# A change to a kernel

A Trainium2 kernel in raw Bass. Each change is traced through the code before it is run; then its result is given, and at the end why.

## The inputs

From the reference program:

~~~python
D_MODEL = 1024
BATCH = 1
SEQ = 256
DEPTH = 1
ATTN_HEADS = 8
HEAD_DIM = D_MODEL // 16
ATTN_WIDTH = ATTN_HEADS * HEAD_DIM
ROPE_DIM = HEAD_DIM // 4
ROPE_THETA = 500000.0
MOBA_BLOCK = 256
MOBA_TOP_K = 3
QUERY_CHUNK = 64
POOL_WINDOWS = (2, 4, 8, 16)
POOL_GROUPS = len(POOL_WINDOWS)
POOL_WIDTH = D_MODEL // 2
POOL_GROUP_DIM = POOL_WIDTH // POOL_GROUPS
N_BRANCHES = 2
IN_WIDTH = 3 * ATTN_WIDTH + POOL_WIDTH + N_BRANCHES * D_MODEL
D_FF = 2816
CONV_WIDTH = 3
EPS = 1e-6
NEG_INF = -1e30
DEPTH_2 = 2
MLA_HEADS = 8
MLA_NOPE = 64
MLA_ROPE = 32
MLA_V = 64
Q_LORA = 384
KV_LORA = 256
ROPE_BASE = 10000.0
DSA_HEADS = 8
DSA_DIM = 64
IDX_HEADS = 8
IDX_DIM = 32
TOPK_MAX = 256
D_MIX = MLA_HEADS * MLA_V + DSA_HEADS * DSA_DIM
N_EXPERTS = 16
N_GROUPS = 4
EXPERTS_PER_GROUP = N_EXPERTS // N_GROUPS
TOP_K_EXPERTS = 2
GROUP_SCORE_K = 2
D_FF_EXPERT = 512
ALPHA = (2.0 * DEPTH_2) ** 0.25
BETA = (8.0 * DEPTH_2) ** -0.25
Q_BLOCK = 128
LN_EPS = 1e-5
RMS_EPS = 1e-6
def setup_inputs(seed=0):
    out = dict(first_inputs(seed))
    for name, value in second_inputs(seed + 1).items():
        if name != "x":
            out[name + "_2"] = value
    return out
def setup_inputs(seed=0):
    import zlib
    import numpy as np
    out = dict(_drawn_inputs(seed))
    spreads = {}
    factors = {'norm_mix_g': 3.395,
     'q_norm_g': 8.0,
     'k_norm_g': 8.0,
     'norm_ffn_g': 2.992,
     'conv_b': 3.099,
     'q_norm_g_2': 8.0,
     'kv_norm_g_2': 8.0,
     'router_bias_2': 4.12}
    for name, (base, spread) in spreads.items():
        noise = np.random.default_rng([zlib.crc32(name.encode()), seed]).standard_normal(out[name].shape)
        drawn = base * np.exp(spread * noise) if base else spread * noise
        out[name] = __import__('jax').numpy.asarray(drawn.astype(out[name].dtype))
    for name, factor in factors.items():
        out[name] = (out[name] * factor).astype(out[name].dtype)
    return out
~~~

## The kernel

This version passes the check below. Parts that the changes do not touch are left out, as marked.

~~~python
from contextlib import ExitStack
import numpy as np
import concourse.bass as bass
from concourse import mybir
F32 = mybir.dt.float32
F32R = mybir.dt.float32r
BF16 = mybir.dt.bfloat16
ACT = mybir.ActivationFunctionType
ALU = mybir.AluOpType
AX = mybir.AxisListType
P = 128
SEQ, D = 256, 1024
HALVES = SEQ // P
DC = D // P
# ... lines 15 to 26 left out
QC, KVC = Q_LORA // P, KV_LORA // P
ROPE2 = KR // 2
MLA_D = HD + KR
IDX_HEADS, IDX_D = 8, 32
# ... lines 31 to 40 left out
EXPERTS, EGROUPS, EPG, TOP_E = 16, 4, 4, 2
SLOTS = 64
# ... lines 43 to 49 left out
N_FIRST, N_GAINS, N_CONV, N_TABLES, N_ROUTER = 7, 2, 2, 3, 2
TAKEN = -3e38
X_CHUNKS = "p (q c) -> p c q"
RING = 3
SLAB = 2048
# ... lines 55 to 76 left out
C_SIN2 = C_COS2 + HALVES * ROPE2
C_TRI = C_SIN2 + HALVES * ROPE2
C_BEFORE = C_TRI + EPG * EPG
C_ONE = C_BEFORE + P
# ... lines 81 to 87 stand in the diff
V_BG = V_G1 + DC
V_G2 = V_BG + 2 * DC
V_PS = V_G2 + DC
V_QA = V_PS + GROUPS
V_KVA = V_QA + LAYERS * QC
V_N = V_KVA + LAYERS * KVC
SEMAPHORES = """x_in first_in gains_in conv_in tables_in router_in ln_in out_stored
# ... lines 95 to 101 left out
 gated ab_summed half_out left_out heads_turned heads_high heads_low x_updated
 scores logits bias_ready probs flipped probs_turned weighted sums_inverted heads_saved
 acc_closed tap2 tap1 taps_g taps_v silu_done act_ready act_hi act_lo
 in_saved0 in_saved1 qup_saved0 qup_saved1 kv_saved0 kv_saved1 pads_zero
# ... lines 106 to 112 stand in the diff
MOE_COUNTS |= {f"moe_{name}": EXPERTS for name in """silu_done act_gated turned turned_copied map_ready out_high out_ready scattered""".split()}
SEMAPHORES += list(MOE_COUNTS)
SEMAPHORES += """late_own late_in late_hot late_gathered late_xg late_raised late_silu late_gated
 late_turned late_act late_map late_lowered late_high late_out""".split()
def constants():
    c = np.zeros((P, C_N), np.float32)
    c[:, C_ID:C_ID + P] = np.eye(P)
    t = np.arange(SEQ)
    for half in range(HALVES):
        q = half * P + np.arange(P)
        at = half * SEQ
        c[:, C_MASK + at:C_MASK + at + SEQ] = np.where(t[None, :] <= q[:, None], 0.0, NEG)
        c[:, C_DIST + at:C_DIST + at + SEQ] = t[None, :] - q[:, None]
        for g, w in enumerate(POOL_WINDOWS):
            s = q
            inside = (s[:, None] <= t[None, :]) & (s[:, None] > t[None, :] - w)
            band = inside / np.minimum(t + 1.0, w)[None, :] - (s[:, None] == t[None, :])
            at = C_BAND + (g * HALVES + half) * SEQ
            c[:, at:at + SEQ] = band
        for n, theta, ccos, csin in ((ROPE1, 500000.0, C_COS1, C_SIN1), (ROPE2, 10000.0, C_COS2, C_SIN2)):
            inv = (np.float32(theta) ** (-np.arange(n, dtype=np.float32) / np.float32(n))).astype(np.float32)
            ang = q.astype(np.float32)[:, None] * inv[None, :]
            c[:, ccos + half * n:ccos + (half + 1) * n] = np.cos(ang)
            c[:, csin + half * n:csin + (half + 1) * n] = np.sin(ang)
    for e in range(EPG):
        for j in range(e):
            c[:, C_TRI + e * EPG + j] = 1.0
    c[:, C_BEFORE:C_ONE] = np.arange(P)[:, None] < np.arange(P)[None, :]
# ... lines 141 to 148 stand in the diff
        self.eng, self.sems, self.count = eng, sems, {}
    def next(self, name, k=1):
        self.count[name] = self.count.get(name, 0) + k
        self.eng.wait_ge(self.sems[name], self.count[name])
    def skip(self, name, k=1):
        self.count[name] = self.count.get(name, 0) + k
# ... lines 155 to 157 left out
def build(nc, A, out):
    ctx = ExitStack()
    with ctx:
        def sb(name, shape, dt=F32):
            return ctx.enter_context(nc.sbuf_tensor(name, shape, dt))
        S = {name: ctx.enter_context(nc.semaphore(name)) for name in SEMAPHORES}
        bank = [ctx.enter_context(nc.psum_tensor(f"bank{i}", [P, 512], F32)) for i in range(8)]
        const = sb("const", [P, C_KEPT])
        vec = sb("vec", [P, V_N])
        conv = sb("conv", [P, TAPS + 1, 2 * FFC])
        router_w = sb("router_w", [P, DC, EXPERTS])
# ... lines 169 to 174 left out
        raw = sb("raw", [P, RING, SLAB])
# ... lines 176 to 178 left out
        with nc.sbuf_tensor("marks", [P, P + 2], BF16) as marks, \
                nc.sbuf_tensor("picked", [P, HALVES * EXPERTS], BF16) as picked:
            pass
        value = sb("value", [P, HALVES, WIDTH])
        with nc.sbuf_tensor("q_r", [P, SLAB], F32R) as q_r, nc.sbuf_tensor("k_r", [P, SLAB], F32R) as k_r:
# ... lines 184 to 186 left out
        one_hot = sb("one_hot", [P, 2, HALVES, EPG, SLOTS], F32R)
        slot_gate = sb("slot_gate", [P, 2])
        rounds = sb("rounds", [P, 1], mybir.dt.int32)
        with nc.sbuf_tensor("attention_slot", [P, SLAB], F32) as attention_slot:
            pass
        logit = sb("logit", [P, 2, SEQ])
# ... lines 193 to 201 left out
        route = sb("route", [P, 8, HALVES * EXPERTS])
        with nc.sbuf_tensor("hi", [P, RING, SLAB], F32R) as hi, \
                nc.sbuf_tensor("lo", [P, RING, SLAB], F32R) as lo, \
# ... lines 205 to 211 stand in the diff
        expert_out = sb("expert_out", [P, 2, 512], F32R)
        slot_to_token = sb("slot_to_token", [P, 2, SEQ], F32R)
        act_t = sb("act_t", [P, 2, FFE // P, SLOTS])
        hot_gate = sb("hot_gate", [P, 2, HALVES, P])
        ident = const[:, C_ID:C_ID + P]
        mask = const[:, C_MASK:C_DIST].rearrange("p (a t) -> p a t", a=HALVES)
        dist = const[:, C_DIST:C_COS1].rearrange("p (a t) -> p a t", a=HALVES)
        before, one = marks[:, 0:P], marks[:, P:P + 1]
        def table(at, n):
            return const[:, at:at + HALVES * n].rearrange("p (a n) -> p a n", a=HALVES)
        cos1, sin1 = table(C_COS1, ROPE1), table(C_SIN1, ROPE1)
        cos2, sin2 = table(C_COS2, ROPE2), table(C_SIN2, ROPE2)
        tri = const[:, C_TRI:C_BEFORE].rearrange("p (e j) -> p e j", e=EPG)
# ... lines 225 to 247 left out
        place = route[:, 3, :]
        def row_chunks(part, half, i):
            return x_rows[:, part, half, 512 * i:512 * (i + 1)].rearrange("p (c q) -> p c q", q=P)
        def x_chunks(half, i):
            return x[:, half, :].rearrange(X_CHUNKS, c=DC)[:, 4 * i:4 * i + 4, :]
        def act_out(t):
            return t.rearrange("s (c p) -> s p c", c=FFE // P)
        def by_slab(t):
# ... lines 256 to 263 stand in the diff
        gain_banks = [bank[0:2], [bank[3], bank[2]]]
        biased, rank = route[:, 3, :], route[:, 5, :]
        TIE = [P, HALVES * EGROUPS, EPG, EPG]
        def slab_of(tile, n, k):
            return lambda width: tile[:, n % RING, 0:k * width].rearrange("p (k n) -> p k n", k=k)
        moe_slots = [wide_b[:]] + [raw[:, i, :] for i in range(RING)]
        moe_slots += [moe_w[:, RING * part + i, :] for i in (2, 0, 1) for part in range(2)]
        moe_slots += [q_t[:].rearrange("p h t -> p (h t)"), k_t[:].rearrange("p h t -> p (h t)")]
        moe_slots += [xn[:].rearrange("p a n -> p (a n)"), flat[:, 2 * FFE:2 * FFE + SLAB], wide_a[:]]
        moe_slots += [attention_slot[:]]
        RAW_SLOT, RING_SLOT, XN_SLOT = 1, 1 + RING, 12
# ... lines 275 to 279 left out
        def high(n):
            return q_r[:] if apart_from_ring(n) else hi[:, n % RING, :]
        def low(n):
            return k_r[:] if apart_from_ring(n) else lo[:, n % RING, :]
# ... lines 284 to 289 left out
        def wait_raw(eng, n, j=None, per=0):
            eng.wait_ge(S[f"raw_in{n % RING}"], 16 * count(n // RING + 1, j, per // RING))
        def wait_slot(eng, name, n, j=None, per=0):
            if (j is not None or n >= RING) and not apart_from_ring(n):
                eng.wait_ge(S[name], count(n - RING + 1, j, per))
        def moe_wait(eng, layer, name, n):
            eng.wait_ge(S[name], layer * MOE_COUNTS[name] + n)
        def further_rounds(eng, layer):
            eng.wait_ge(S["rounds_known"], layer + 1)
# ... lines 299 to 331 left out
        def _(sp):
            def load(n, src, j=None, per=0):
                k, width = src.shape[1], src.shape[2]
                if j is not None or n >= RING:
                    sp.wait_ge(S["lo_done"], count(n - RING + 1, j, per))
                dst = raw[:, n % RING, 0:k * width].rearrange("p (k n) -> p k n", k=k)
                sp.dma_start(dst, src).then_inc(S[f"raw_in{n % RING}"], 16)
# ... lines 339 to 368 left out
            for layer in range(LAYERS):
# ... lines 370 to 385 left out
                def moe_load(m, src):
# ... lines 387 to 395 left out
                    elif m < MOE_SLOTS:
                        sp.wait_ge(S["router_logits"], layer + 1)
# ... lines 398 to 427 left out
        def _(pool):
# ... lines 429 to 432 left out
            nc.gpsimd.memset(one_hot[:].bitcast(F32), 0.0).then_inc(S["fills_set"], 1)
# ... lines 434 to 439 left out
            def rotate(x1, x2, tmp, shape):
# ... lines 441 to 444 left out
                nc.gpsimd.tensor_tensor(x1, tmp(0), tmp(1), ALU.subtract).then_inc(S["rope_summed"], 1)
# ... lines 446 to 452 left out
            pool.dma_start(router_w[:], A["router_w_2"].rearrange("(k p) e -> p k e", p=P)).then_inc(S["router_in"], 16)
            pool.dma_start(router_b[:], A["router_bias_2"].partition_broadcast(P)).then_inc(S["router_in"], 16)
# ... lines 455 to 457 left out
            for layer in range(LAYERS):
# ... lines 459 to 491 left out
                w.skip("rope_summed", 2)
                w.next("turned_a", 8)
                load_ln(A["ln1_g_2"][layer], A["ln1_b_2"][layer])
                for n in range(layer_base(layer) + L_O, layer_base(layer) + L_O + 4):
                    wait_slab(pool, "lo_done", n - 1)
                    wait_slab(pool, "hi_done", n)
                    for i in range(4):
                        part = slice(512 * i, 512 * (i + 1))
                        ins = nc.gpsimd.tensor_tensor(low(n)[:, part], raw[:, n % RING, part],
                                                      high(n)[:, part].bitcast(F32), ALU.subtract)
                    ins.then_inc(S["lo_done"], 1)
                pool.wait_ge(S["weighted"], 2 * HEADS * (2 * layer + 2))
                nc.gpsimd.tensor_copy(marks[:, 0:P + 1], const[:, C_BEFORE:C_ONE + 1]).then_inc(S["marks_made"], 1)
                for i in range(HALVES):
                    root(1, i)
                pool.wait_ge(S["ln_done"], 2 * HALVES * layer + HALVES)
                w.next("compared", 2)
                nc.gpsimd.tensor_tensor(route_pairs[1], route_pairs[1], tri.unsqueeze(1).broadcast_to(TIE), ALU.mult)\
# ... lines 510 to 515 stand in the diff
                for i in range(HALVES):
                    root(1, i)
        @block.scalar
        def _(act):
            w = Waits(act, S)
            split = [0]
            def split_hi(n, j=None, per=0, size=SLAB):
                wait_raw(act, n, j, per)
                wait_slot(act, "slab_used", n, j, per)
                nc.scalar.copy(high(n)[:, 0:size], raw[:, n % RING, 0:size]).then_inc(S["hi_done"], 1)
            def split_quarter(n, i):
# ... lines 527 to 529 left out
                part = slice(512 * i, 512 * (i + 1))
                ins = nc.scalar.copy(high(n)[:, part], raw[:, n % RING, part])
                if i == 3:
                    ins.then_inc(S["hi_done"], 1)
                    split[0] += 1
            def splits_to(n):
                while split[0] <= min(n, S_END - 1):
                    m = split[0]
                    short = (m - S_BLOCK2) % PER_LAYER if m >= S_BLOCK2 else -1
                    size = {L_IN_C: DC * (IN2 - D - 512), L_UK: 1024, L_UV: 1024}.get(short, SLAB)
                    size = 3 * 4 * MLA_D if short in (L_QUP, L_QUP + 1) else size
                    split_hi(m, size=size)
                    split[0] += 1
# ... lines 543 to 558 left out
            def table_params():
                act.dma_start(const[:, C_MASK:C_KEPT], A["constants"][:, C_MASK:C_KEPT]).then_inc(S["tables_in"], 16)
# ... lines 561 to 573 left out
            def feature_major(chunks, gain=None, low=False, to=xs):
                for b in range(0, chunks, 2):
                    k = min(2, chunks - b)
                    w.next("fm_turned")
                    src = fm_bank(fm[0], low)[:, 0:k * SEQ].rearrange("p (c t) -> p c t", c=k)
                    if gain is None:
                        nc.scalar.copy(to[:, b:b + k, 0:SEQ], src).then_inc(S["fm_hi"], 1)
                    else:
                        for c in range(k):
                            nc.scalar.activation(xs[:, b + c, 0:SEQ], src[:, c, :], ACT.Copy,
                                                 scale=vec[:, gain(b + c):gain(b + c) + 1]).then_inc(S["fm_hi"], 1)
                    fm[0] += 1
# ... lines 586 to 610 left out
            def save_half(n, name, saves):
                wait_slab(act, "slab_used", n)
                for dst, src in saves:
                    nc.scalar.copy(dst, src).then_inc(S[name], 1)
# ... lines 615 to 618 left out
            nc.scalar.copy(vec[:], bank[0][:, 0:V_N]).then_inc(S["params_copied"], 1)
# ... lines 620 to 668 left out
            for g in range(GROUPS):
                nc.scalar.activation(xs[:, 4 + g, 0:SEQ], bank[6 + g // 2][:, (g % 2) * SEQ:(g % 2 + 1) * SEQ],
                                     ACT.Copy, scale=vec[:, V_PS + g:V_PS + g + 1]).then_inc(S["mixed_hi"], 1)
# ... lines 672 to 677 left out
            for i in range(4):
                w.next("ab_summed")
                nc.scalar.copy(xs[:, 2 * i:2 * i + 2, 0:SEQ], mix[:, 2 * i:2 * i + 2, :]).then_inc(S["mixed_hi"], 1)
# ... lines 681 to 685 left out
            def ffn_step(n, par, j, jj=None):
# ... lines 687 to 689 left out
                for side in (0, 1):
# ... lines 691 to 695 left out
                    for c in range(2):
                        at = j * 2 + side * FFC + c
                        nc.scalar.activation(y[:, side, c, :], bank[side][:, c * SEQ:(c + 1) * SEQ], ACT.Identity,
                                             bias=conv[:, TAPS, bass.ds(at, 1)],
                                             scale=conv[:, 2, bass.ds(at, 1)]).then_inc(S["tap2"], 1)
# ... lines 701 to 703 left out
                nc.scalar.copy(act_s[:, par, :, 0:SEQ], y[:, 1, :, :]).then_inc(S["act_hi"], 1)
# ... lines 705 to 708 left out
            split[0] = S_BLOCK2
            splits_to(S_BLOCK2 + L_IN + 1)
            earlier = None
            for layer in range(LAYERS):
                b = layer_base(layer)
                feature_major(DC)
# ... lines 715 to 725 left out
                w.skip("in_saved0", 1)
                w.skip("in_saved1", 3)
                splits_to(b + L_QUP + 1)
                save_half(b + L_IN_B + 1, "in_saved0", [(proj[:, 0, D:D + 512], bank[4][:])])
                def turned_b(at):
                    act.wait_ge(S["turned_b"], 6 * layer + at + 1)
                    nc.scalar.copy(sparse_t[:, 2 * TURN_B[at]:2 * TURN_B[at] + 2, :],
                                   bank[6][:].rearrange("p (c t) -> p c t", c=2)).then_inc(S["copied_even"], 1)
                def idx_relu(i):
# ... lines 735 to 737 left out
                    nc.scalar.activation(logit[:, i % 2, 0:keys], bank[6 + i % 2][:, 0:keys], ACT.Relu,
                                         scale=IDX_D ** -0.5).then_inc(S["idx_relu"], 1)
# ... lines 740 to 743 left out
                feature_major(QC + KVC, lambda c: V_QA + QC * layer + c if c < QC else V_KVA + KVC * layer + c - QC,
# ... lines 745 to 761 left out
                for i in range(4):
                    w.next("turned_a")
                    nc.scalar.copy(q_t[:, 2 * i:2 * i + 2, :], bank[4 + 2 * (i % 2)][:].rearrange("p (c t) -> p c t", c=2))\
# ... lines 765 to 772 stand in the diff
                    nc.scalar.copy(dst, src).then_inc(S["heads_high"], 1)
                def heads_beside(i):
                    if i in (1, 2):
                        heads_high(i - 1)
# ... lines 777 to 782 left out
                def rows_high(half):
                    act.wait_ge(S["ln_done"], 2 * HALVES * layer + 1 + half)
                    for i in range(2):
                        nc.scalar.copy(row_chunks(0, half, i), x_chunks(half, i)).then_inc(S["rows_hi"], 1)
# ... lines 787 to 800 stand in the diff
                                   from_[:].rearrange("p (c e s) -> p e c s", c=2, e=EPG)).then_inc(S["moe_xg_ready"], 1)
                def silu(e):
                    moe_wait(act, layer, "moe_used", first_pair(e) + 4)
                    if e:
                        moe_wait(act, layer, "moe_act_gated", e)
                    nc.scalar.activation(silu_e, bank[e % 2][0:SLOTS, :], ACT.Silu).then_inc(S["moe_silu_done"], 1)
                def turned_copied(e):
                    moe_wait(act, layer, "moe_turned", e + 1)
                    nc.scalar.copy(act_t[:, e % 2], bank[3][:, 0:SEQ].rearrange("p (c s) -> p c s", s=SLOTS))\
                        .then_inc(S["moe_turned_copied"], 1)
                def out_copied(e):
# ... lines 812 to 815 left out
                    nc.scalar.activation(expert_out[:, 0, :], bank[2][:], ACT.Copy, scale=slot_gate[:, e % 2:e % 2 + 1])\
# ... lines 817 to 830 left out
                split[0] = b + PER_LAYER
                splits_to(b + PER_LAYER)
                out_copied(EXPERTS - 1)
                def late_expert(e, t):
                    act.wait_ge(S["late_gathered"], t + 1)
                    nc.scalar.copy(xg[:, 0, 0], bank[0][:].rearrange("p (c s) -> p c s", c=DC)).then_inc(S["late_xg"], 1)
# ... lines 837 to 839 left out
                    nc.scalar.copy(act_t[:, 0], bank[3][:, 0:SEQ].rearrange("p (c s) -> p c s", s=SLOTS))\
# ... lines 841 to 843 left out
                    nc.scalar.activation(expert_out[:, 0, :], bank[2][:], ACT.Copy, scale=slot_gate[:, 0:1])\
# ... lines 845 to 851 left out
        def _(dve):
            w = Waits(dve, S)
            split = [0]
            tt = nc.vector.tensor_tensor
            def split_lo(n, j=None, per=0, size=SLAB):
                wait_slab(dve, "hi_done", n, j, per)
                tt(low(n)[:, 0:size], raw[:, n % RING, 0:size], high(n)[:, 0:size].bitcast(F32),
                   ALU.subtract).then_inc(S["lo_done"], 1)
# ... lines 860 to 876 left out
            def feature_major(chunks, gain=None, low=False, to=xs):
                for b in range(0, chunks, 2):
                    k = min(2, chunks - b)
                    w.next("fm_hi", 1 if gain is None else k)
                    src = fm_bank(fm[0], low)[:, 0:k * SEQ].rearrange("p (c t) -> p c t", c=k)
                    if gain is None:
                        tt(to[:, b:b + k, SEQ:2 * SEQ], src, to[:, b:b + k, 0:SEQ].bitcast(F32), ALU.subtract)\
                            .then_inc(S["fm_lo"], 1)
                    else:
                        for c in range(k):
                            ins = nc.vector.scalar_tensor_tensor(
                                out=xs[:, b + c, SEQ:2 * SEQ], in0=src[:, c, :],
                                scalar=vec[:, gain(b + c):gain(b + c) + 1],
                                in1=xs[:, b + c, 0:SEQ].bitcast(F32), op0=ALU.mult, op1=ALU.subtract)
                        ins.then_inc(S["fm_lo"], 1)
                    fm[0] += 1
            def rotate(x1, x2, c, s, tmp, shape, step="rope"):
                c, s = (t.unsqueeze(2).broadcast_to(shape) for t in (c, s))
                for dst, a, t in ((0, x1, c), (1, x2, s), (2, x2, c), (3, x1, s)):
                    tt(tmp(dst), a, t, ALU.mult).then_inc(S["rope_products"], 1)
                w.next("rope_products", 4)
                tt(x1, tmp(0), tmp(1), ALU.subtract).then_inc(S["rope_summed"], 1)
                tt(x2, tmp(2), tmp(3), ALU.add).then_inc(S["rope_summed"], 1)
# ... lines 900 to 943 left out
            def router():
                def step(ins):
                    ins.then_inc(S["router_step"], 1)
# ... lines 947 to 952 left out
                dve.wait_ge(S["router_in"], 16 * N_ROUTER)
# ... lines 954 to 960 left out
                tt(route_pairs[1], other, own, ALU.is_equal).then_inc(S["compared"], 1)
                tt(route_pairs[0], other, own, ALU.is_gt).then_inc(S["compared"], 1)
                two = [P, n_groups, 2, 2]
                sums = route[:, 6:8, :].rearrange("p i n -> p (i n)")[:, 0:6 * n_groups].rearrange("p (g s) -> p g s", s=6)
                tt(sums[:, :, 0:4].rearrange("p g (i j) -> p g i j", i=2), v[:, :, 0:2].unsqueeze(3).broadcast_to(two),
                   v[:, :, 2:4].unsqueeze(2).broadcast_to(two), ALU.add).then_inc(S["router_step"], 1)
                tt(sums[:, :, 4:6], v[:, :, 0:EPG:2], v[:, :, 1:EPG:2], ALU.add).then_inc(S["router_step"], 1)
# ... lines 968 to 985 left out
                nc.vector.scalar_tensor_tensor(out=by_group(picked[:]), in0=by_group(rank), scalar=TOP_E - 0.5,
                                               in1=is_top.unsqueeze(2).broadcast_to([P, n_groups, EPG]),
                                               op0=ALU.is_lt, op1=ALU.mult).then_inc(S["chosen"], 1)
            def counted_place():
                w.next("chosen")
                nc.vector.tensor_scalar(route[:, 4, :], picked[:], -ELSEWHERE, ELSEWHERE, ALU.mult, ALU.add)\
                    .then_inc(S["router_step"], 1)
                w.next("router_step")
                w.next("counted")
                tt(place, route[:, 4, :], bank[3][:, 0:HALVES * EXPERTS], ALU.add).then_inc(S["router_step"], 1)
                w.next("router_step")
            def shares():
                def step(ins):
                    ins.then_inc(S["router_step"], 1)
# ... lines 1000 to 1008 left out
            def rounds_needed():
                def step(ins):
                    ins.then_inc(S["router_step"], 1)
# ... lines 1012 to 1018 left out
                nc.vector.tensor_copy(rounds[:], route[:, 1, 0:1]).then_inc(S["rounds_known"], 1)
            iota = const[:, C_IOTA:C_IOTA + SLOTS]
            def rows_lo(half):
                for i in range(2):
                    w.next("rows_hi")
                    tt(row_chunks(1, half, i), x_chunks(half, i), row_chunks(0, half, i).bitcast(F32), ALU.subtract)\
                        .then_inc(S["rows_lo"], 1)
            def experts(layer, earlier):
# ... lines 1027 to 1034 left out
                def gated_slots(e):
                    if e >= 2:
                        moe_wait(dve, layer, "moe_turned", e - 1)
                    for half in range(HALVES):
                        at = EXPERTS * half + e
                        nc.vector.tensor_scalar(hot_gate[:, e % 2, half, :].rearrange("p (v s) -> p v s", v=2),
                                                iota.unsqueeze(1).broadcast_to([P, 2, SLOTS]), place[:, at:at + 1],
                                                route[:, 0, at:at + 1], ALU.is_equal, ALU.mult).then_inc(S["moe_hot_ready"], 1)
                def gated(e):
# ... lines 1044 to 1046 left out
                    tt(act_out(act_e), by_slab(bank[e % 2][SLOTS:P, :]), by_slab(silu_e), ALU.mult).then_inc(S["moe_act_gated"], 1)
# ... lines 1048 to 1090 left out
                def late_expert(e, t):
# ... lines 1092 to 1095 left out
                    for half in range(HALVES):
                        own = place[:, bass.ds(e + EXPERTS * half, 1)].broadcast_to([P, SLOTS])
                        tt(one_hot[:, 0, half, 0, :], iota, own, ALU.is_equal).then_inc(S["late_own"], 1)
# ... lines 1099 to 1105 left out
                    tt(act_out(act_e), by_slab(bank[1][SLOTS:P, :]), by_slab(silu_e), ALU.mult).then_inc(S["late_gated"], 1)
# ... lines 1107 to 1128 left out
            tt(sq, qk_heads, qk_heads, ALU.mult).then_inc(S["qk_summed"], 1)
# ... lines 1130 to 1141 left out
            for i in range(2):
# ... lines 1143 to 1146 left out
                tt(part, part, gain, ALU.mult).then_inc(S["qk_gained"], 1)
# ... lines 1148 to 1174 left out
            for g in range(GROUPS):
                nc.vector.scalar_tensor_tensor(
                    out=xs[:, 4 + g, SEQ:2 * SEQ], in0=bank[6 + g // 2][:, (g % 2) * SEQ:(g % 2 + 1) * SEQ],
                    scalar=vec[:, V_PS + g:V_PS + g + 1], in1=xs[:, 4 + g, 0:SEQ].bitcast(F32),
                    op0=ALU.mult, op1=ALU.subtract).then_inc(S["mixed_lo"], 1)
# ... lines 1180 to 1185 left out
            def mixed_low(i):
                w.next("mixed_hi")
                tt(xs[:, 2 * i:2 * i + 2, SEQ:2 * SEQ], mix[:, 2 * i:2 * i + 2, :],
                   xs[:, 2 * i:2 * i + 2, 0:SEQ].bitcast(F32), ALU.subtract).then_inc(S["mixed_lo"], 1)
            w.next("gated", 4)
            for i in range(4):
# ... lines 1192 to 1200 left out
                tt(mix[:, 2 * i:2 * i + 2, :], mix[:, 2 * i:2 * i + 2, :], part, ALU.add).then_inc(S["ab_summed"], 1)
            mixed_low(3)
            splits_to(S_OUT + 3)
            def add_to_x(first, half):
                for i in range(2):
                    part = x[:, half, 512 * i:512 * (i + 1)]
                    tt(part, part, bank[first + 2 * half + i][:], ALU.add).then_inc(S["x_updated"], 1)
# ... lines 1208 to 1220 left out
            def ffn_step(n, par, j, jj=None):
# ... lines 1222 to 1240 left out
                tt(y[:, 1, :, :], y[:, 0, :, :], y[:, 1, :, :], ALU.mult).then_inc(S["act_ready"], 1)
# ... lines 1242 to 1255 left out
            for layer in range(LAYERS):
# ... lines 1257 to 1319 left out
                for half in range(HALVES):
                    keys = P * (half + 1)
                    dst = score[:, half, 0:keys]
                    tt(dst, dst, mask[:, half, 0:keys], ALU.add).then_inc(S["idx_masked"], 1)
# ... lines 1324 to 1352 left out
                def heads_low(i):
                    w.next("heads_high")
                    dst, src = heads_of(i, 1)
                    tt(dst, src, heads_of(i, 0)[0].bitcast(F32), ALU.subtract).then_inc(S["heads_low"], 1)
# ... lines 1357 to 1362 left out
                def ln_mean(norm, i):
# ... lines 1364 to 1374 left out
                    tt(stat[:, 1, 6 + i:7 + i], stat[:, 0, 2 * i:2 * i + 1], stat[:, 0, 2 * i + 1:2 * i + 2], ALU.add)\
# ... lines 1376 to 1384 left out
                def columns(norm, which):
                    if norm:
                        return [(slice(512 * c, 512 * (c + 1)), gain_banks[which][c][:]) for c in range(2)]
                    return [(slice(512 * c, 512 * (c + 1)), ln_gb[:, which, 512 * c:512 * (c + 1)]) for c in range(2)]
# ... lines 1389 to 1399 left out
                for i in range(HALVES):
# ... lines 1401 to 1405 left out
                        w.next("ln_in", 32)
                    ln_scale(0, i)
                    ln_variance(i)
                    ln_shift(0, i)
# ... lines 1410 to 1421 stand in the diff
                for i in range(HALVES):
                    w.next("acc_closed")
                    ln_mean(1, i)
                w.skip("ln_in", 32)
# ... lines 1426 to 1435 left out
        def _(pe):
            w = Waits(pe, S)
            mm = nc.tensor.matmul
            def turn(dst, src):
                return nc.tensor.transpose(dst, src, ident[0:src.shape[0], 0:src.shape[0]])
            fm = [0]
            def turn_pair(b, chunks, src, low):
                w.upto("fm_lo", fm[0] - FM_BANKS + 1)
                for c in range(b, min(b + 2, chunks)):
                    for half in range(HALVES):
                        at = (c - b) * SEQ + half * P
                        ins = turn(fm_bank(fm[0], low)[:, at:at + P], src(c, half))
                ins.then_inc(S["fm_turned"], 1)
                fm[0] += 1
            def feature_major(chunks, src, ahead=DC, low=False):
                first = fm[0]
                turned = [ahead]
                for b in range(0, min(chunks, ahead), 2):
                    turn_pair(b, chunks, src, low)
                def chunk_there(c):
                    if c % 2 == 0:
                        if c + ahead == turned[0] < chunks:
                            turn_pair(turned[0], chunks, src, low)
                            turned[0] += 2
                        w.upto("fm_lo", first + c // 2 + 1)
                return chunk_there
            def fm_ready():
                w.upto("fm_lo", fm[0])
            def by_columns(n):
                def there(half, c):
                    if c % (DC // 2) == 0:
                        pe.wait_ge(S["ln_done" if c else "ln_left"], n + 1 + half)
                return there
# ... lines 1469 to 1471 left out
            def feature_major_by_half(src, there):
                first = fm[0]
                w.upto("fm_lo", first)
                for half in range(HALVES):
                    for c in range(DC):
                        there(half, c)
                        at = (c % 2) * SEQ + half * P
                        ins = turn(fm_bank(first + c // 2)[:, at:at + P], src(c, half))
                        if half and c % 2:
                            ins.then_inc(S["fm_turned"], 1)
                fm[0] += DC // 2
                def chunk_there(c):
                    if c % 2 == 0:
                        w.upto("fm_lo", first + c // 2 + 1)
                return chunk_there
# ... lines 1487 to 1577 left out
            def busy(n, to):
                for _ in range(n):
                    mm(to[:], zeros[:], zeros[:, 0:1].broadcast_to([P, 512]), start=True, stop=True)
# ... lines 1581 to 1592 left out
            turn(bank[0][:, 0:V_N], rows).then_inc(S["turned_params"], 1)
            busy(13, bank[1])
            w.next("normed", HALVES)
            fm_chunk = feature_major(DC, lambda c, half: xn[:, half, c * P:(c + 1) * P], ahead=8)
# ... lines 1597 to 1654 left out
            fm_chunk = feature_major(4, lambda c, half: xn[:, half, c * P:(c + 1) * P], ahead=4)
# ... lines 1656 to 1671 left out
            fm_chunk = feature_major_by_half(lambda c, half: xn[:, half, c * P:(c + 1) * P], normed_half)
# ... lines 1673 to 1691 left out
            for layer in range(LAYERS):
                b = layer_base(layer)
                if layer:
                    fm_chunk = feature_major_by_half(lambda c, half: x[:, half, c * P:(c + 1) * P],
                                                     by_columns(2 * HALVES * layer - HALVES))
                else:
                    w.next("x_updated", 8)
                    fm_chunk = feature_major(DC, lambda c, half: x[:, half, c * P:(c + 1) * P], ahead=4)
# ... lines 1700 to 1703 left out
                fm_chunk = feature_major(QC + KVC, lambda c, half: xn[:, half, c * P:(c + 1) * P], ahead=4, low=True)
# ... lines 1705 to 1757 left out
                for i in range(4):
                    for src, to, copied in ((q_up, bank[4 + 2 * (i % 2)], "copied_q"),
                                            (k_up, bank[5 + 2 * (i % 2)], "copied_k")):
                        w.upto(copied, 4 * layer + i - 1 if i else 0)
                        for c in range(2):
                            for half in range(HALVES):
                                at = c * SEQ + half * P
                                ins = turn(to[:, at:at + P], src[:, half, 2 * i + c, :])
# ... lines 1766 to 1795 left out
                def turn_heads(i):
                    for at, (c, half) in enumerate([(2 * i + c, half) for c in range(2) for half in range(HALVES)] if i < 2
                                                   else [(4 + c, i - 2) for c in range(4)]):
                        to = bank[6 + i if i < 2 else 2 + i]
                        ins = turn(to[:, at * P:(at + 1) * P], xn[:, half, c * P:(c + 1) * P])
# ... lines 1801 to 1814 left out
                          lambda h: sparse_t[:, T_DK + h % 2, :],
                          lambda h, c: proj[:, c, AT_DV:AT_DV + HD], beside=out_beside)
                pe.wait_ge(S["logits"], units[0])
                out_groups(1, 0, 4)
# ... lines 1819 to 1839 stand in the diff
                w.next("marks_made")
                w.next("chosen")
                first, second = (picked[:, EXPERTS * half:EXPERTS * (half + 1)] for half in range(HALVES))
                all_ones = one.broadcast_to([P, P])
                mm(bank[3][:, 0:EXPERTS], before, first, start=True, stop=True)
                mm(bank[3][:, EXPERTS:2 * EXPERTS], all_ones, first, start=True, stop=False)
                mm(bank[3][:, EXPERTS:2 * EXPERTS], before, second, start=False, stop=True)
                mm(bank[3][:, 2 * EXPERTS:3 * EXPERTS], all_ones, first, start=True, stop=False)
                ins = mm(bank[3][:, 2 * EXPERTS:3 * EXPERTS], all_ones, second, start=False, stop=True)
                ins.then_inc(S["counted"], 1)
                busy(4, bank[2])
                def gather_step(g, f, to):
                    moe_wait(pe, layer, "moe_one_hot", HALVES * (g + 1))
                    for c in range(2):
                        chunk = slice((2 * f + c) * P, (2 * f + c + 1) * P)
                        for half in range(HALVES):
                            for part in range(2):
                                ins = mm(to[:, c * 256:(c + 1) * 256], x_rows[:, part, half, chunk],
                                         one_hot[:, g % 2, half], start=half == 0 and part == 0,
# ... lines 1859 to 1863 left out
                def raise_half(to, rows_, gate, up, h):
                    for k in range(4):
                        kk = 4 * h + k
                        mm(to[0:SLOTS, :], rows_[:, kk, :], gate[:, k, :], start=kk == 0, stop=kk == DC - 1)
                        ins = mm(to[SLOTS:P, :], rows_[:, kk, :], up[:, k, :], start=kk == 0, stop=kk == DC - 1)
                    return ins
                def lower_half(act, down, h):
                    for k in range(2):
                        kk = 2 * h + k
                        for c in range(2):
                            ins = mm(bank[2][SLOTS * c:SLOTS * (c + 1), :], act[:, kk, :],
                                     down[:, k, 512 * c:512 * (c + 1)], start=kk == 0, stop=kk == 3)
                    return ins
                def turn_hot(at):
                    for half in range(HALVES):
                        ins = turn(bank[3][:, SEQ + half * P:SEQ + (half + 1) * P], hot_gate[:, at, half, :])
# ... lines 1880 to 1885 left out
                def add_out(at):
                    for half in range(HALVES):
                        for split_ in range(2):
                            for c in range(2):
                                part = slice(SLOTS * c, SLOTS * (c + 1))
                                ins = mm(acc[half][c][:], slot_to_token[part, at, half * P:(half + 1) * P],
# ... lines 1892 to 1922 left out
                pe.wait_ge(S["rows_lo"], 2 * HALVES * (layer + 1))
# ... lines 1924 to 1995 left out
~~~

## The check

Each version is built for the chip and then run in the instruction-level simulator with its race detector on. The run must end, and the outputs must be finite and agree with the reference within bounds. A version can fail by a data race, a semaphore race, a deadlock, NaN or inf, wrong values, a read of memory that it has not written, or a refusal by the build. The simulator fills memory that was never written with NaN and refuses most reads of bytes that still belong to an earlier tile.

## Change 1, to the kernel above

~~~diff
--- before.py
+++ after.py
@@ -81,7 +81,7 @@
 C_IOTA = C_ONE + 1
 C_FULL = C_IOTA + SLOTS
 C_FOLD = C_FULL + SEQ // SLOTS - 1
-C_KEPT = C_FOLD + EXPERTS
+C_KEPT = C_FOLD
 C_BAND = C_KEPT
 C_N = C_BAND + GROUPS * HALVES * SEQ
 V_G1 = 0
@@ -106,7 +106,7 @@
  kr_spread turned_a copied_q copied_k stage_zero staged turned_b copied_even copied_odd
  idx_scores idx_relu idx_added idx_masked topk_step sel_step
  gains_spread ln_added ln_mean_step ln_scaled ln_left ln_done
- router_w_hi router_w_lo router_parts parts_copied router_logits router_exp router_step compared rank_step ranked chosen marks_made counted rounds_known rows_hi rows_lo""".split()
+ x_turned x_turned_even x_turned_odd router_logits router_exp router_step compared rank_step ranked chosen marks_made counted rounds_known rows_hi rows_lo""".split()
 MOE_COUNTS = {"moe_used": MOE_SLABS, "moe_one_hot": HALVES * EGROUPS, "moe_gathered": 4 * EGROUPS,
               "moe_xg_ready": 4 * EGROUPS - 2, "moe_xg_odd": 2, "moe_hot_ready": HALVES * EXPERTS}
 MOE_COUNTS |= {f"moe_in{i}": 16 * len(range(i, MOE_SLABS, MOE_SLOTS)) for i in range(MOE_SLOTS)}
@@ -141,8 +141,6 @@
     c[:, C_ONE] = 1.0
     c[:, C_IOTA:C_FULL] = np.arange(SLOTS)
     c[:, C_FULL:C_FOLD] = SLOTS * np.arange(1, SEQ // SLOTS)
-    for part in range(2):
-        c[part * EXPERTS:(part + 1) * EXPERTS, C_FOLD:C_KEPT] = np.eye(EXPERTS)
     return c
 class Waits:
     def __init__(self, eng, sems):
@@ -205,7 +203,7 @@
                 nc.sbuf_tensor("act_r", [P, 2 * 2 * 2 * SEQ], F32R) as act_r, \
                 nc.sbuf_tensor("gates", [P, 2 * DC, SEQ], F32) as gates:
             pass
-        with nc.sbuf_tensor("rings", [P, 2 * RING, SLAB], F32), nc.sbuf_tensor("xr", [P, DC, 2 * SEQ], F32R) as xr:
+        with nc.sbuf_tensor("rings", [P, 2 * RING, SLAB], F32), nc.sbuf_tensor("x_t", [P, DC, SEQ], F32) as x_t:
             pass
         moe_w = sb("moe_w", [P, 2 * RING, SLAB])
         xg = sb("xg", [P, 2, EPG, DC, SLOTS])
@@ -256,8 +254,9 @@
             return t.rearrange("s (p c) -> s p c", c=FFE // P)
         def act_chunk(t, c):
             return t[:, c * P:(c + 1) * P]
-        router_s = one_hot[:].rearrange("p b a e s -> p (b a e s)").rearrange("p (k s) -> p k s", k=DC)
-        logit_parts = logit[0:2 * EXPERTS, 0, :]
+        def turned_rows(half, b):
+            at = slice(half * P, (half + 1) * P)
+            return x_t[:, 2 * b:2 * b + 2, at], bank[4 + b][:].rearrange("p (c t) -> p c t", c=2)[:, :, at]
         route_pairs = [value[:, 1, 256 * i:256 * i + HALVES * EGROUPS * EPG * EPG]
                        .rearrange("p (g e j) -> p g e j", e=EPG, j=EPG) for i in range(2)]
         gain_rows = [value[32 * i:32 * i + 1].rearrange("p a n -> p (a n)") for i in range(2)]
@@ -510,6 +509,10 @@
                     .then_inc(S["rank_step"], 1)
                 w.next("rank_step")
                 nc.gpsimd.tensor_tensor(route_pairs[0], route_pairs[0], route_pairs[1], ALU.add).then_inc(S["ranked"], 1)
+                for i in range(2):
+                    pool.wait_ge(S["rows_hi"], 2 * HALVES * layer + 3 + i)
+                    nc.gpsimd.tensor_tensor(row_chunks(1, 1, i), x_chunks(1, i), row_chunks(0, 1, i).bitcast(F32),
+                                            ALU.subtract).then_inc(S["rows_lo"], 1)
                 moe_wait(pool, layer, "moe_hot_ready", 1)
                 for row, src in zip(gain_rows, (A["ln2_g_2"][layer], A["ln2_b_2"][layer])):
                     pool.dma_start(row, src.unsqueeze(0)).then_inc(S["ln_in"], 16)
@@ -765,8 +768,6 @@
                         .then_inc(S["copied_q"], 1)
                     w.skip("turned_a")
                 attention(after=lambda i: split_quarter(b + L_O + (i - 4) // 4, (i - 4) % 4) if 4 <= i < 16 else None)
-                act.wait_ge(S["router_in"], 16 * N_ROUTER)
-                nc.scalar.copy(router_s[:, :, 0:EXPERTS], router_w[:]).then_inc(S["router_w_hi"], 1)
                 def heads_high(i):
                     act.wait_ge(S["heads_turned"], 4 * layer + i + 1)
                     dst, src = heads_of(i, 0)
@@ -787,14 +788,19 @@
                 centred_squares(0)
                 wait_slab(act, "slab_used", b + L_O + 1)
                 rows_high(0)
+                def rows_turned(half, b):
+                    act.wait_ge(S["x_turned"], 8 * layer + 4 * half + b + 1)
+                    dst, src = turned_rows(half, b)
+                    nc.scalar.copy(dst, src).then_inc(S["x_turned_odd" if b % 2 else "x_turned_even"], 1)
+                for i in range(4):
+                    rows_turned(0, i)
                 centred_squares(1)
-                feature_major(DC, to=xr)
+                rows_turned(1, 0)
+                rows_turned(1, 2)
+                w.next("router_logits")
+                nc.scalar.activation(route[:, 0, :], bank[3][:, 0:HALVES * EXPERTS], ACT.Exp, scale=-1.0)\
+                    .then_inc(S["router_exp"], 1)
                 rows_high(1)
-                w.next("router_parts")
-                nc.scalar.copy(logit_parts, bank[0][0:2 * EXPERTS, 0:SEQ]).then_inc(S["parts_copied"], 1)
-                w.next("router_logits")
-                nc.scalar.activation(route[:, 0, :], bank[1][:, 0:HALVES * EXPERTS], ACT.Exp, scale=-1.0)\
-                    .then_inc(S["router_exp"], 1)
                 def gathered_step(g, f, from_):
                     moe_wait(act, layer, "moe_gathered", 4 * g + f + 1)
                     nc.scalar.copy(xg[:, g % 2, :, 2 * f:2 * f + 2, :],
@@ -1410,12 +1416,11 @@
                     if i == 0:
                         rows_lo(0)
                 w.next("ln_done", HALVES)
-                w.next("router_w_hi")
-                dve.wait_ge(S["router_in"], 16 * N_ROUTER)
-                tt(router_s[:, :, EXPERTS:2 * EXPERTS], router_w[:], router_s[:, :, 0:EXPERTS].bitcast(F32),
-                   ALU.subtract).then_inc(S["router_w_lo"], 1)
-                feature_major(DC, to=xr)
-                rows_lo(1)
+                for i in (1, 3):
+                    dve.wait_ge(S["x_turned"], 8 * layer + 4 + i + 1)
+                    dst, src = turned_rows(1, i)
+                    nc.vector.tensor_copy(dst, src).then_inc(S["x_turned_odd"], 1)
+                w.skip("rows_hi", 2)
                 router()
                 split[0] = b + PER_LAYER
                 earlier = experts(layer, earlier)
@@ -1819,21 +1824,24 @@
                 w.next("heads_saved")
                 turn_heads(3)
                 out_groups(1, 4, 2 * DC)
-                busy(15, bank[2])
-                fm_chunk = feature_major_by_half(lambda c, half: x[:, half, c * P:(c + 1) * P],
-                                                 by_columns(2 * HALVES * layer))
-                w.next("router_w_hi")
-                w.next("router_w_lo")
-                for k in range(DC):
-                    fm_chunk(k)
-                    for part in range(2):
-                        ins = mm(bank[0][:, 0:SEQ], router_s[:, k, :], xr[:, k, part * SEQ:(part + 1) * SEQ],
-                                 start=k == 0 and part == 0, stop=k == DC - 1 and part == 1)
-                ins.then_inc(S["router_parts"], 1)
-                w.next("parts_copied")
+                there = by_columns(2 * HALVES * layer)
+                pe.wait_ge(S["router_in"], 16 * N_ROUTER)
                 for half in range(HALVES):
-                    ins = mm(bank[1][:, EXPERTS * half:EXPERTS * (half + 1)], logit_parts[:, half * P:(half + 1) * P],
-                             const[0:2 * EXPERTS, C_FOLD:C_KEPT], start=True, stop=True)
+                    for c in range(DC):
+                        there(half, c)
+                        at = (c % 2) * SEQ + half * P
+                        ins = turn(bank[4 + c // 2][:, at:at + P], x[:, half, c * P:(c + 1) * P])
+                        if c % 2:
+                            ins.then_inc(S["x_turned"], 1)
+                    if half == 0:
+                        busy(3, bank[2])
+                    for c in range(DC):
+                        if c % 2 == 0:
+                            w.next(("x_turned_even", "x_turned_odd")[c // 2 % 2])
+                        ins = mm(bank[3][:, EXPERTS * half:EXPERTS * (half + 1)], x_t[:, c, half * P:(half + 1) * P], router_w[:, c, :],
+                                 start=c == 0, stop=c == DC - 1)
+                    if half == 0:
+                        busy(4, bank[2])
                 ins.then_inc(S["router_logits"], 1)
                 open_acc()
                 busy(11, bank[2])
~~~

### Trace

1. Hunks in order.
 - `C_KEPT = C_FOLD`: `const` loses 16 columns, and `C_BAND` and `C_N` shift.
 - Semaphores: `router_w_hi router_w_lo router_parts parts_copied` go; `x_turned x_turned_even x_turned_odd` come.
 - `constants()`: the fold matrix goes.
 - `xr` [P,8,512] F32R becomes `x_t` [P,8,256] F32 at the same offset.
 - `router_s` and `logit_parts` go; `turned_rows` pairs `x_t` with banks 4 to 7.
 - Pool: gains the half-1 `rows_lo` subtractions.
 - ACT: `router_s` copy, `feature_major` and the parts copy go; `rows_turned` is added, exp reads bank 3, and `rows_high(1)` moves after it.
 - DVE: `router_s`, `feature_major` and `rows_lo(1)` go; two copies and `w.skip("rows_hi", 2)` come.
 - PE: transposes go to banks 4 to 7, logits to bank 3, with fp32 operands.

2. Constants. `C_FULL:C_FOLD` is 3 columns, matching `np.arange(1, SEQ // SLOTS)`. The table DMA uses `C_MASK:C_KEPT` on both sides. Every band index goes through `C_BAND`. No printed surviving line uses the fold, so this hunk is consistent.

3. Data layout. PE writes `bank[4 + c // 2][:, at:at + P]` with `at = (c % 2) * SEQ + half * P`. For c=5, half=1 that is bank 6, columns 384 to 511. `turned_rows(1, 2)` views bank 6 as [P,2,256], takes 128:256, and stores to `x_t[:, 4:6, 128:256]`; chunk 5 comes from column 256+128=384. The matmul reads `x_t[:, 5, 128:256]` as [128 features, 128 tokens] against `router_w[:, 5, :]`, [128,16]. `router_w` was loaded as `"(k p) e -> p k e"`, and the transposed slice is `c*P:(c+1)*P`, so features agree. Output is [128 tokens,16] at columns 0:16 or 16:32, the layout exp reads. Both operands are F32 in SBUF and the output is PSUM, which is legal.

4. Accumulation in bank 3. Half 0 runs c=0..7 with `start=c == 0`, then half 1 does the same on other columns. By the Trainium skill's PSUM page, a first matmul clears the written bits of the whole bank but not the data. Half 0's group is finished by then, so its sums stay.

5. Counts of `x_turned`. PE adds one per odd c: 4 per half, 8 per layer. ACT waits for 8·layer+4·half+b+1: in layer 0, 1,2,3,4 and then 5,7. DVE waits for `8 * layer + 4 + i + 1`: 6 and 8. Layer 1 starts at 9. Each wait names the transpose pair that filled its bank.

6. Counts of even and odd. Half 0 on ACT: b=0,2 add even to 2 and b=1,3 add odd to 2. Half 1: ACT adds even to 4, DVE adds odd to 4. PE takes c=0 even, c=2 odd, c=4 even, c=6 odd: 1,1,2,2 and then 3,3,4,4. Can a DVE increment meet a half-0 wait on odd? DVE first waits `x_turned` 6, which PE issues after its half-0 waits passed. That closes the mixed-incrementer question, and layer 1 repeats it.

7. PSUM conflicts. Half-1 transposes write the same banks that ACT read in half 0. PE has waited for all four half-0 copies by c=6, before transposing half 1. Within a half, PE writes bank 5 while ACT reads bank 4; in half 1 DVE reads 5 and 7, ACT 4 and 6. No two engines share a bank unsignalled. `open_acc()` follows all four half-1 waits. Exp reads bank 3 after `router_logits`; PE's next printed write to bank 3 waits for `chosen`, which follows `router_exp` in the DVE router. The busy matmuls use bank 2.

8. Could bank 3, or banks 4 to 7, still hold unread attention output? `turn_heads` used banks 4 to 7, and out_groups consumes the copies made from them before the new transposes on PE. The banks of `out_groups` are left out. The first bank-3 write follows half 0's `ln_done`; half 1's output need not have been read by then. The passing code put `busy(15, bank[2])` right after `out_groups(1, ...)`, so bank 2 was not holding that half. The printed lines show no clash, but this remains a dependence on unseen lines.

9. Deadlock. ACT now does `rows_turned(0, 0..3)` before `centred_squares(1)`. Those need half-0 transposes, which need `ln_left` and `ln_done` for half 0 and `router_in` 32. DVE produces half 0 in trip i=0, and its `rows_lo(0)` needs two `rows_hi`, given by `rows_high(0)` earlier on ACT. ACT then reaches `centred_squares(1)`, which frees half 1. ACT copies b=0,2, DVE copies b=1,3 after both `ln_done`, PE finishes, exp runs, then `rows_high(1)`. Pool waits for `compared`, then `rows_hi`, and ACT needs nothing that Pool does after that point before `rows_high(1)`. No cycle.

10. `rows_hi` and `rows_lo`. ACT gives 4 `rows_hi` per layer; Pool waits for 4·layer+3 and +4, exactly the half-1 chunks. DVE's skip of 2 keeps its counter at 4 per layer, so layer 1 waits for 5 and 6. `rows_lo` receives 2 from DVE and 2 from Pool, and PE waits for `2 * HALVES * (layer + 1)`, the total. DVE's two come before `compared`, which Pool awaited, so they are ordered. Pool reads `x` in SBUF after its `ln_done` wait and writes F32R as it does in `low(n)`; no PSUM is involved, so GpSimd may run it. `x` is rewritten only after `acc_closed`, behind PE's `rows_lo` wait.

11. Removed blocks. PE, ACT and DVE each lose one 8-chunk feature-major, 4 of `fm_turned`, `fm_hi` and `fm_lo`, and `fm[0]` drops by 4 on all three. The waits are relative, so they stay matched. `fm_bank` is left out; a shift of four keeps a rotation over four. With `router_s` gone, `one_hot` keeps only its memset and its expert use. DVE reaches that use after Pool's much later `ranked` chain.

12. `router_logits` used to imply that `rows_high(1)` was done. Now it does not, and SP uses it to admit expert loads. `rows_high(1)` reads `x` and writes `x_rows`, which the experts need afterwards, so a load cannot legitimately target those bytes. `router_logits` still covers all `x_t` copies through the even and odd waits.

13. `x_t` bytes. It is 8 KiB at the start of the old 16 KiB `xr`, after 48 KiB of rings; `moe_w` takes those 48 KiB and `xg` follows, so `x_t` lies on `xg`. ACT first writes `xg` after `router_logits`, when PE has read `x_t`. In layer 1, `x_t` is written after PE transposes that follow layer 0's experts. Each `x_t` element is written before PE reads it: 4 pairs per half, all waited for.

14. Weighing. No printed line yields a fault. The riskiest access is the half-1 transpose into banks 4 to 7 after ACT's reads, closed by `w.next(("x_turned_even", "x_turned_odd")[c // 2 % 2])`. The Pool `rows_lo` is closed by its `rows_hi` wait. The residual doubt is the bank map of `out_groups`. The forecast is a pass, with fp32 logits at least as accurate as the split ones.

Verdict before the run: it passes the check (chance of passing: 85 in 100).

### Result

The version passed the check.

## Why change 1 passed

A near version failed with a data race:

~~~text
RaceCondition: Single-core race (core 0)
READ(raw) without proper synchronization with prior op WRITE(raw) that updates raw_in0 to 400, but this READ only waited on raw_in0 >= 384. The prior op is SDMA packets on HWDGE queue of SP (qSPDynamicHW) engines 0,1,2,3,4,5,6,7,8,9,10,11,12,13,14,15 (#171 on engine 0).
Prior Instruction I-393 :  SP DMACopy wait:S[lo_done]>=70 out=[dt.float32@raw_set:[[6144, 128], [1024, 2], [1, 1024]]] in=[dt.float32@in_w_in_2_set+1646592:[[1608, 128], [205824, 2], [1, 1024]]] queue=qSPDynamicHW mode=Copy oob_is_err=True cce_op=AluOpType.bypass single_packet=False ant_dge_precooked=True  update:S[raw_in0]+=16
[cut]
~~~

From that version to this one:

~~~diff
--- before.py
+++ after.py
@@ -793,6 +793,6 @@
                     dst, src = turned_rows(half, b)
                     nc.scalar.copy(dst, src).then_inc(S["x_turned_odd" if b % 2 else "x_turned_even"], 1)
-                for b in range(4):
-                    rows_turned(0, b)
+                for i in range(4):
+                    rows_turned(0, i)
                 centred_squares(1)
                 rows_turned(1, 0)
@@ -1417,7 +1417,7 @@
                         rows_lo(0)
                 w.next("ln_done", HALVES)
-                for b in (1, 3):
-                    dve.wait_ge(S["x_turned"], 8 * layer + 4 + b + 1)
-                    dst, src = turned_rows(1, b)
+                for i in (1, 3):
+                    dve.wait_ge(S["x_turned"], 8 * layer + 4 + i + 1)
+                    dst, src = turned_rows(1, i)
                     nc.vector.tensor_copy(dst, src).then_inc(S["x_turned_odd"], 1)
                 w.skip("rows_hi", 2)
~~~

The weak place is a Python name. ACT sets `b = layer_base(layer)` and, after the new copy loop, still runs `split[0] = b + PER_LAYER` and `splits_to(b + PER_LAYER)`; DVE also runs `split[0] = b + PER_LAYER` after its loop. This version loops with `for i in range(4)` and `for i in (1, 3)`, so `b` keeps the layer's base. Inside `rows_turned(half, b)` the `b` is a parameter and harms nothing.

In the near version both loops used `b` and left it at 3 on both engines, so the split slab number became `3 + PER_LAYER`. `wait_raw` computes its threshold from that number.

The message fits. I-393 waits `lo_done` >= 70, which in `load` is n - 3 + 1, so n = 72 in slot 0, and its completion brings `raw_in0` to 16 * 25 = 400. The read had only waited for 384, the 24th load, slab 69. The message does not name the reader; an ACT `split_hi` copy is likely, since ACT is the printed engine that waits on `raw_in`. The rule is Python scoping plus `wait_raw`, both in the code. The rest holds by counted semaphores: each `x_turned` wait names its transpose pair, and `rows_lo` still reaches four per layer. No run here shows the chip.

The trace in hindsight. The forecast was right. Steps 5, 6 and 10 decided it: `x_turned` reaches 8 per layer, the even and odd counts 4 each, and `rows_hi` and `rows_lo` 4 each. The trace never asked whether the new loop variables overwrite the `b` that `split[0] = b + PER_LAYER` reads later, so the risk shown by the near version was left unexamined, though step 14 named another as riskiest. Step 8 rested on the left-out bank map of `out_groups`, step 11 on left-out `fm_bank`, and step 12 guessed that no load reaches the `x` and `x_rows` bytes. The pass settles these doubts for the simulator only.

To carry over. When a change adds a loop to a long builder function, check that its loop variable does not rebind a name, such as a slab base, that later lines use to compute indices and wait thresholds.
